# A change to a kernel

A Trainium2 kernel in Tile for eight cores. Each change is traced through the code before it is run; then its result is given, and at the end why.

## The inputs

From the reference program:

~~~python
D_MODEL = 1024
BATCH = 1
SEQ = 512
DEPTH = 1
N_HEADS = 8
N_KV = 2
GQ = N_HEADS // N_KV
HD = 64
Q_WIDTH = N_HEADS * HD
KV_WIDTH = N_KV * HD
WINDOW = 128
BLK = 128
N_FGROUPS = 4
FG_DIM = 128
F_WIDTH = N_FGROUPS * FG_DIM
N_BUCKETS = 32
MAX_DIST = 128
D_FF = 2816
EPS = 1e-6
NEG = -1e30
IN_WIDTH = Q_WIDTH + 2 * KV_WIDTH + F_WIDTH + 2 * D_MODEL
kernel_name = "hybrid_window_gqa_fnet_gated_macaron"
_drawn_inputs = setup_float32
def setup_float32(seed: int = 0) -> dict:
    key = jax.random.key(0)
    ks = jax.random.split(key, 20)
    f32 = jnp.float32
    def w(k, shape, fan_in):
        return jax.random.normal(k, shape, f32) * (fan_in ** -0.5)
    def gain(k, shape):
        return 1.0 + 0.02 * jax.random.normal(k, shape, f32)
    return {
        "x": jax.random.normal(ks[0], (BATCH, SEQ, D_MODEL), f32),
        "g_ffn1": gain(ks[1], (DEPTH, D_MODEL)),
        "w_up1": w(ks[2], (DEPTH, D_MODEL, 2 * D_FF), D_MODEL),
        "w_down1": w(ks[3], (DEPTH, D_FF, D_MODEL), D_FF),
        "g_mix": gain(ks[4], (DEPTH, D_MODEL)),
        "w_in": w(ks[5], (DEPTH, D_MODEL, IN_WIDTH), D_MODEL),
        "b_gate": 0.01 * jax.random.normal(ks[6], (DEPTH, 2 * D_MODEL), f32),
        "sink": 0.5 * jax.random.normal(ks[7], (DEPTH, N_HEADS), f32),
        "rel_bias": 0.5 * jax.random.normal(ks[8], (N_BUCKETS, N_HEADS), f32),
        "w_branch_a": w(ks[9], (DEPTH, Q_WIDTH, D_MODEL), Q_WIDTH),
        "w_branch_b": w(ks[10], (DEPTH, F_WIDTH, D_MODEL), F_WIDTH),
        "w_out": w(ks[11], (DEPTH, D_MODEL, D_MODEL), D_MODEL),
        "g_ffn2": gain(ks[12], (DEPTH, D_MODEL)),
        "w_up2": w(ks[13], (DEPTH, D_MODEL, 2 * D_FF), D_MODEL),
        "w_down2": w(ks[14], (DEPTH, D_FF, D_MODEL), D_FF),
        "g_final": gain(ks[15], (D_MODEL,)),
    }
def setup_float32(seed=0):
    import zlib
    import numpy as np
    out = dict(_drawn_inputs(seed))
    spreads = {}
    factors = {'g_ffn1': 6.11,
     'g_mix': 7.208,
     'b_gate': 64.0,
     'sink': 8.0,
     'g_ffn2': 7.717,
     'g_final': 8.168}
    for name, (base, spread) in spreads.items():
        noise = np.random.default_rng([zlib.crc32(name.encode()), seed]).standard_normal(out[name].shape)
        drawn = base * np.exp(spread * noise) if base else spread * noise
        out[name] = __import__('jax').numpy.asarray(drawn.astype(out[name].dtype))
    for name, factor in factors.items():
        out[name] = (out[name] * factor).astype(out[name].dtype)
    return out
def setup_inputs():
    return {k: jnp.asarray(v).astype(jnp.bfloat16) for k, v in setup_float32(0).items()}
~~~

## The kernel

This version passes the check below.

~~~python
import numpy as np
import ml_dtypes
import concourse.bass as bass
import concourse.tile as tile
from concourse import mybir
BF = mybir.dt.bfloat16
F32 = mybir.dt.float32
F16 = mybir.dt.float16
I32 = mybir.dt.int32
MAGIC = float(0x5F204000)
RS_R1, RS_B, RS_C0, RS_C3 = 2.0172807434242364, -1.3375883791519332, 1.765450589203098, -0.6877953664671215
ACT = mybir.ActivationFunctionType
ALU = mybir.AluOpType
AX = mybir.AxisListType
ENG = mybir.EngineType
ALL = ("core_a", "core_b", "hbm")
EPS = 1e-6
HID = 352
UPW = 2 * HID
def input_shard_spec():
    return {
        "w_down1": (None, ALL, None),
        "w_down2": (None, ALL, None),
        "w_branch_a": (None, None, ALL),
        "w_branch_b": (None, None, ALL),
        "w_out": (None, ALL, None),
    }
def _constants():
    p = np.arange(128)
    ident = np.eye(128)
    ones = np.full((128, 128), 1.0 / 1024)
    sel = (p[:, None] % 16 == np.arange(16)[None, :]).astype(np.float64)
    ang = 2 * np.pi * np.outer(p, p) / 128
    one = np.ones((128, 64))
    epsr = np.zeros((128, 128))
    epsr[0] = np.float32(EPS).astype(ml_dtypes.bfloat16).astype(np.float64)
    epsr[1] = EPS - epsr[0]
    cst = np.concatenate([ident, ones, 0.5 * sel, epsr, one, np.cos(ang), np.sin(ang), ident[::-1]], axis=1)
    s = np.arange(512)
    k1 = np.arange(257)
    k2 = np.arange(1, 256)
    a1 = 2 * np.pi * (np.outer(s, k1) % 512) / 512
    a2 = 2 * np.pi * (np.outer(s, k2) % 512) / 512
    dft = np.concatenate([np.cos(a1), np.sin(a2)], axis=1) / 256.0
    dft = dft.reshape(4, 128, 512).transpose(1, 0, 2).reshape(128, 2048)
    rel = np.arange(512) - 255
    n = np.abs(rel)
    half, max_exact = 16, 8
    n_safe = np.maximum(n, 1).astype(np.float32)
    large = max_exact + (np.log(n_safe / max_exact) / np.log(128 / max_exact) * (half - max_exact)).astype(np.int32)
    large = np.minimum(large, half - 1)
    bucket = (rel > 0).astype(np.int32) * half + np.where(n < max_exact, n, large)
    onehot = np.zeros((33, 512))
    for i in range(512):
        if n[i] <= 128:
            onehot[bucket[i], i] = 1.0
        else:
            onehot[32, i] = -1e30
    bf = lambda a: np.ascontiguousarray(a.astype(np.float32)).astype(ml_dtypes.bfloat16)
    return bf(cst), bf(dft), bf(onehot)
def kernel(tc, ins, outs):
    nc = tc.nc
    out = outs[0]
    cst_np, dft_np, oh_np = _constants()
    cst_d = nc.inline_tensor(cst_np, name="cst_tab")
    dft_d = nc.inline_tensor(dft_np, name="dft_tab")
    oh_d = nc.inline_tensor(oh_np, name="oh_tab")
    sync, act, dve, pe, pool = nc.sync, nc.scalar, nc.vector, nc.tensor, nc.gpsimd
    pid = sync.partition_id()
    from contextlib import ExitStack
    with ExitStack() as es:
        sb = es.enter_context(tc.sbuf_pool(name="sb", bufs=1))
        wk = es.enter_context(tc.sbuf_pool(name="wk", bufs=2))
        dr = es.enter_context(tc.tile_pool(name="dr", bufs=1, space=bass.MemoryType.DRAM))
        psA = es.enter_context(tc.psum_pool(name="psA", bufs=4))
        psD = es.enter_context(tc.psum_pool(name="psD", bufs=2))
        psS = es.enter_context(tc.psum_pool(name="psS", bufs=2))
        def mm_tile():
            return psA.tile([128, 512], F32, name="mm")
        def dn_tile():
            return psD.tile([128, 512], F32, name="dn")
        def sm_tile():
            return psS.tile([128, 512], F32, name="sm")
        xloc = sb.tile([64, 1024], BF, name="xloc")
        cst = sb.tile([128, 464], BF, name="cst")
        trg = sb.tile([128, 384], BF, name="trg")
        ident, ones = cst[:, 0:128], cst[:, 128:256]
        sel50, epsr, one = cst[:, 256:272], cst[0:2, 272:400], cst[0:2, 400:464]
        cosd, sind = trg[:, 0:128], trg[:, 128:256]
        g1b = sb.tile([8, 128], BF, name="g1b")
        gb = sb.tile([24, 128], BF, name="gb")
        gbg = sb.tile([2, 128], BF, name="gbg")
        wu = [sb.tile([128, 8 * UPW + 32], BF, name=f"wu{l}") for l in range(2)]
        wd = [sb.tile([128, 3, 1024], BF, name=f"wd{l}") for l in range(2)]
        wqk = sb.tile([128, 8, 128], BF, name="wqk")
        wvf = sb.tile([128, 8, 128], BF, name="wvf")
        wg = sb.tile([128, 2, 8, 128], BF, name="wg")
        wba = sb.tile([64, 8, 128], BF, name="wba")
        wbb = sb.tile([128, 4, 128], BF, name="wbb")
        wo = sb.tile([128, 1024], BF, name="wo")
        dft = sb.tile([128, 4, 512], BF, name="dft")
        oh = sb.tile([33, 512], BF, name="oh")
        rb = sb.tile([33, 1], BF, name="rb")
        skb = sb.tile([1, 1], BF, name="skb")
        scr = dr.tile([1, 512], BF, name="scr")
        bias = sb.tile([128, 384], BF, name="bias")
        brev = sb.tile([128, 384], BF, name="brev")
        w_in = ins["w_in"][0]
        def UPIECE(l, k, i, gated=False):
            v = wu[l][:, 0 : 8 * UPW].rearrange("p (c k f) -> p c k f", c=8, k=2)
            src = ins["w_up1" if l == 0 else "w_up2"][0].rearrange("(c p) (k f) -> p c k f", p=128, k=2)
            sl = slice(4 * i, 4 * i + 4)
            if gated:
                gate(v[0:1, 4 * i, k, 0:1])
            sync.dma_start(out=v[:, sl, k], in_=src[:, sl, k, bass.ds(pid * HID, HID)])
        def load_down(l, w):
            sync.dma_start(out=wd[l][:, 0:2, :], in_=w[0, 0:256].rearrange("(c p) f -> p c f", p=128))
            sync.dma_start(out=wd[l][0:96, 2, :], in_=w[0, 256:352])
        def load_in(dst, start, n):
            sync.dma_start(out=dst, in_=w_in[:, bass.ds(start, n)].rearrange("(c p) f -> p c f", p=128))
        def gate(t):
            dve.memset(t, 0.0)
        act.dma_start(out=cst[:], in_=cst_d[:, 0:464])
        act.dma_start(out=g1b[:], in_=ins["g_ffn1"][0].rearrange("(c p) -> c p", p=128))
        xr = ins["x"][0].rearrange("(j r) d -> j r d", j=4)
        sync.dma_start(out=xloc[:], in_=xr[:, bass.ds(pid * 16, 16), :])
        UPIECE(0, 0, 0)
        UPIECE(0, 0, 1)
        UPIECE(0, 1, 0)
        def SMALL():
            for i, g in enumerate(("g_mix", "g_ffn2", "g_final")):
                src = ins[g][0] if len(ins[g].shape) == 2 else ins[g][:]
                sync.dma_start(out=gb[8 * i : 8 * i + 8, :], in_=src.rearrange("(c p) -> c p", p=128))
            bg = ins["b_gate"][0].rearrange("(k r p) -> k r p", k=2, p=128)
            sync.dma_start(out=gbg[:], in_=bg[:, bass.ds(pid, 1), :].rearrange("k r p -> (k r) p"))
            sync.dma_start(out=rb[0:32, :], in_=ins["rel_bias"][:, bass.ds(pid, 1)])
            sync.dma_start(out=skb[:], in_=ins["sink"][:, bass.ds(pid, 1)])
            sync.dma_start(out=oh[:], in_=oh_d[:, :])
        def LOADS1():
            gate(wd[0][0:1, 0, 0:1])
            load_down(0, ins["w_down1"])
            load_in(wqk[:, :, 0:64], pid * 64, 64)
            load_in(wqk[:, :, 64:128], (pid // 4) * 64 + 512, 64)
            load_in(wvf[:, :, 0:64], (pid // 4) * 64 + 640, 64)
            load_in(wvf[:, :, 64:128], pid * 64 + 768, 64)
        def GPIECE(k, h):
            gate(wg[0:1, k, 4 * h, 0:1])
            start = pid * 128 + (1280 + 1024 * k)
            src = w_in[:, bass.ds(start, 128)].rearrange("(c p) f -> p c f", p=128)
            sync.dma_start(out=wg[:, k, 4 * h : 4 * h + 4], in_=src[:, 4 * h : 4 * h + 4])
        def BPIECE():
            gate(trg[0:1, 0:1])
            sync.dma_start(out=trg[:], in_=cst_d[:, 464:848])
            sync.dma_start(out=wbb[:], in_=ins["w_branch_b"][0].rearrange("(c p) f -> p c f", p=128))
        def DPIECE(h):
            gate(dft[0:1, 2 * h, 0:1])
            sync.dma_start(out=dft[:, 2 * h : 2 * h + 2].rearrange("p c k -> p (c k)"), in_=dft_d[:, 1024 * h : 1024 * h + 1024])
        def APIECE():
            gate(wba[0:1, 0, 0:1])
            sync.dma_start(out=wba[:], in_=ins["w_branch_a"][0].rearrange("(c p) f -> p c f", p=64))
        def OPIECE():
            gate(wo[0:1, 0:1])
            sync.dma_start(out=wo[:], in_=ins["w_out"][0])
        def WPIECE(h):
            w = ins["w_down2"]
            gate(wd[1][0:1, h, 0:1])
            n = 96 if h == 2 else 128
            sync.dma_start(out=wd[1][0:n, h, :], in_=w[0, h * 128 : h * 128 + n])
        hsrc = [[sb.tile([128, 128], F16, name=f"hs{s}{j}") for j in range(4)] for s in range(3)]
        hall = [[sb.tile([128, 8, 8, 16], F16, name=f"ha{s}{j}") for j in range(4)] for s in range(3)]
        rc = [[sb.tile([128, 1024], BF, name=f"rc{s}{j}") for j in range(4)] for s in range(3)]
        rt = sb.tile([128, 512], BF, name="rt")
        rtall = sb.tile([128, 8, 512], BF, name="rtall")
        ot = [sb.tile([64, 128], BF, name=f"ot{n}") for n in range(4)]
        otall = [sb.tile([64, 8, 128], BF, name=f"oa{n}") for n in range(4)]
        yall = [sb.tile([128, 1024], BF, name=f"yall{j}") for j in range(4)]
        shared = [t[:] for s in range(3) for t in hall[s] + rc[s]] + [rtall[:]] + [t[:] for t in otall] + [t[:] for t in yall]
        cc = es.enter_context(tc.collective(replica_groups=[list(range(8))], shared_outs=shared, sems=36))
        semi = iter(cc.sems)
        def gather(dst, src, pat, dst_ap=None):
            s = next(semi)
            dst_ap = dst[:] if dst_ap is None else dst_ap
            n = cc.remote_dma_broadcast_einops(dst_ap, src, remote_sem=s, repeat=pat)
            cc.wait_inc(s, n, acquire=[dst_ap])
        def gatherh(dst, src):
            gather(dst, src[:], "R p f -> S p R f", dst_ap=dst[:].rearrange("p r c q -> p r (c q)"))
        def scatter(dst, src):
            s = next(semi)
            n = cc.remote_dma_broadcast_einops(dst[:], src[:], remote_sem=s, rearrange="R (S q) f -> S (R q) f")
            cc.wait_inc(s, n, acquire=[dst[:]])
        es.enter_context(tc.manual_schedule(engines={ENG.PE, ENG.Activation, ENG.DVE, ENG.Pool, ENG.SP}))
        gT = sb.tile([128, 34], F32, name="gT")
        xT = sb.tile([128, 8, 64], F32, name="xT")
        dve.memset(wu[0][:, 8 * UPW :], 0.0)
        dve.memset(wu[1][:, 8 * UPW :], 0.0)
        dve.memset(rb[32:33, :], 1.0)
        warm = sb.tile([128, 512], BF, name="warm")
        dve.memset(warm[:], 0.0)
        def rsqrt(m, n, nm):
            y = wk.tile([128, n], F32, name=nm + "y")
            t = wk.tile([128, n], F32, name=nm + "t")
            q = wk.tile([128, n], F32, name=nm + "q")
            dve.tensor_scalar(y[:].bitcast(I32), m.bitcast(I32), -0.5, MAGIC, op0=ALU.mult, op1=ALU.add)
            dve.tensor_tensor(t[:], y[:], y[:], op=ALU.mult)
            dve.tensor_tensor(t[:], t[:], m, op=ALU.mult)
            dve.scalar_tensor_tensor(q[:], t[:], RS_B, t[:], op0=ALU.add, op1=ALU.mult)
            dve.scalar_tensor_tensor(y[:], t[:], RS_R1, y[:], op0=ALU.subtract, op1=ALU.mult)
            dve.scalar_tensor_tensor(y[:], q[:], RS_C0, y[:], op0=ALU.add, op1=ALU.mult)
            return y
        def warmup(n, w=512):
            junk = sm_tile()
            for _ in range(n):
                pe.matmul(junk[:, 0:w], lhsT=warm[:, 0:128], rhs=warm[:, 0:w], start=True, stop=True)
        warmup(7)
        t = sm_tile()
        pe.matmul(t[:, 0:8], lhsT=g1b[:], rhs=ident[0:8, 0:8], start=True, stop=True)
        act.activation(gT[:, 0:8], t[:, 0:8], ACT.Copy, scale=RS_C3)
        x0 = sm_tile()
        for c in range(8):
            pe.matmul(x0[:, c * 16 : c * 16 + 16], lhsT=xloc[0:16, c * 128 : c * 128 + 128], rhs=ident[0:16, 0:16], start=True, stop=True)
        x0v = x0[:, 0:128].rearrange("p (c t) -> p c t", c=8)
        sq00 = sb.tile([128, 8, 16], BF, name="sq00")
        act.activation(sq00[:], x0v, ACT.Square)
        xp = mm_tile()
        for c in range(8):
            pe.matmul(xp[:, c * 64 : c * 64 + 64], lhsT=xloc[:, c * 128 : c * 128 + 128], rhs=ident[0:64, 0:64], start=True, stop=True)
        xpv = xp[:].rearrange("p (c t) -> p c t", c=8)
        sq0 = sb.tile([128, 8, 64], BF, name="sq0")
        act.activation(sq0[:], xpv, ACT.Square)
        act.activation(xT[:], xpv, ACT.Copy)
        g8 = gT[:, 0:8].unsqueeze(2)
        gx00 = sb.tile([128, 8, 16], F32, name="gx00")
        dve.tensor_tensor(gx00[:], x0v, g8.to_broadcast([128, 8, 16]), op=ALU.mult)
        ss0 = sm_tile()
        pe.matmul(ss0[:, 0:16], lhsT=epsr, rhs=one[:, 0:16], start=True, stop=False)
        for c in range(8):
            pe.matmul(ss0[:, 0:16], lhsT=ones, rhs=sq00[:, c, :], start=False, stop=(c == 7))
        rs0 = rsqrt(ss0[:, 0:16], 16, "rn")
        def hput(j, gx, rs):
            dve.tensor_tensor(
                hsrc[0][j][:].rearrange("p (c q) -> p c q", c=8), gx, rs.unsqueeze(1).to_broadcast([128, 8, 16]), op=ALU.mult
            )
            gatherh(hall[0][j], hsrc[0][j])
        hput(0, gx00[:], rs0[:])
        UPIECE(0, 1, 1, gated=True)
        ssp = sm_tile()
        pe.matmul(ssp[:, 0:64], lhsT=epsr, rhs=one, start=True, stop=False)
        for c in range(8):
            pe.matmul(ssp[:, 0:64], lhsT=ones, rhs=sq0[:, c, :], start=False, stop=(c == 7))
        gx0 = sb.tile([128, 8, 64], F32, name="gx0")
        dve.tensor_tensor(gx0[:], xpv, g8.to_broadcast([128, 8, 64]), op=ALU.mult)
        rsr = rsqrt(ssp[:, 0:64], 64, "r0")
        warmup(9)
        for j in range(1, 4):
            hput(j, gx0[:, :, 16 * j : 16 * j + 16], rsr[:, 16 * j : 16 * j + 16])
        LOADS1()
        SMALL()
        xres = [[xT[:, :, 16 * j : 16 * j + 16] for j in range(4)]]
        for s in range(3):
            xres.append([sb.tile([128, 8, 16], F32, name=f"xr{s}{j}")[:] for j in range(4)])
        hid = {}
        gu = {}
        def upmm(l, j, base):
            ha = hall[0 if l == 0 else 2][j]
            t = mm_tile()
            for h in range(3):
                for c in range(8):
                    o = c * UPW + base + h * 128
                    pe.matmul(t[:, h * 128 : h * 128 + 128], lhsT=wu[l][:, o : o + 128], rhs=ha[:, :, c, :], start=(c == 0), stop=(c == 7))
            return t
        def UPA(l, j):
            g = upmm(l, j, 0)
            a = wk.tile([128, 384], F32, name="ag")
            act.activation(a[:], g[:, 0:384], ACT.Silu)
            gu[l, j] = a
        def UPB(l, j):
            a = gu[l, j]
            u = upmm(l, j, HID)
            hd = wk.tile([128, 3, 128], BF, name="hd")
            dve.tensor_tensor(hd[:].rearrange("p h t -> p (h t)"), a[:], u[:, 0:384], op=ALU.mult)
            hid[l, j] = hd
        def evac_rs(s, j, tiles):
            pd = wk.tile([128, 1024], BF, name="pd")
            dve.tensor_copy(pd[:, 0:512], tiles[0][:])
            act.activation(pd[:, 512:1024], tiles[1][:], ACT.Copy)
            scatter(rc[s][j], pd)
        def DOWN(l, j):
            hd = hid[l, j]
            tiles = []
            for half in range(2):
                t = dn_tile()
                for h in range(3):
                    k = 96 if h == 2 else 128
                    pe.matmul(t[:], lhsT=hd[0:k, h, :], rhs=wd[l][0:k, h, half * 512 : half * 512 + 512], start=(h == 0), stop=(h == 2))
                tiles.append(t)
            evac_rs(0 if l == 0 else 2, j, tiles)
        st = {}
        def SUM(s, j):
            t = sm_tile()
            for c in range(8):
                pe.matmul(t[:, c * 16 : c * 16 + 16], lhsT=rc[s][j][:, c * 128 : c * 128 + 128], rhs=sel50, start=True, stop=True)
            x1 = xres[s + 1][j]
            dve.tensor_tensor(x1, t[:, 0:128].rearrange("p (c q) -> p c q", c=8), xres[s][j], op=ALU.add)
            sq = wk.tile([128, 128], BF, name="sq")
            act.activation(sq[:].rearrange("p (c q) -> p c q", c=8), x1, ACT.Square)
            gx = wk.tile([128, 8, 16], F32, name="gx")
            gcol = gT[:, 8 * (s + 1) : 8 * (s + 1) + 8]
            dve.tensor_tensor(gx[:], x1, gcol.unsqueeze(2).to_broadcast([128, 8, 16]), op=ALU.mult)
            st[s, j] = (sq, gx)
        def NORMA(s, j):
            sq, gx = st[s, j]
            t = sm_tile()
            pe.matmul(t[:, 0:16], lhsT=epsr, rhs=one[:, 0:16], start=True, stop=False)
            for c in range(8):
                pe.matmul(t[:, 0:16], lhsT=ones, rhs=sq[:, c * 16 : c * 16 + 16], start=False, stop=(c == 7))
            st["r", s, j] = rsqrt(t[:, 0:16], 16, "rn")
        def NORMB(s, j):
            rs, gx = st["r", s, j], st[s, j][1]
            rsb = rs[:].unsqueeze(1).to_broadcast([128, 8, 16])
            if s < 2:
                dve.tensor_tensor(hsrc[s + 1][j][:].rearrange("p (c q) -> p c q", c=8), gx[:], rsb, op=ALU.mult)
                gatherh(hall[s + 1][j], hsrc[s + 1][j])
            else:
                yT = wk.tile([128, 8, 16], BF, name="yT")
                dve.tensor_tensor(yT[:], gx[:], rsb, op=ALU.mult)
                st["y", j] = yT
        def NORM(s, j):
            NORMA(s, j)
            NORMB(s, j)
        def FIN(j):
            yT = st["y", j]
            yq = wk.tile([16, 1024], BF, name="yq")
            for half in range(2):
                t = dn_tile()
                for c in range(4):
                    pe.matmul(t[0:16, c * 128 : c * 128 + 128], lhsT=yT[:, half * 4 + c, :], rhs=ident, start=True, stop=True)
                if half == 0:
                    dve.tensor_copy(yq[:, 0:512], t[0:16, :])
                else:
                    act.activation(yq[:, 512:1024], t[0:16, :], ACT.Copy)
            gather(yall[j], yq[:], "R q f -> S (R q) f")
            sync.dma_start(out=out[0, 128 * j : 128 * j + 128, :], in_=yall[j][:])
        qT = sb.tile([64, 512], F16, name="qT")
        kT = sb.tile([64, 512], F16, name="kT")
        vf = sb.tile([128, 4, 128], BF, name="vf")
        at = {}
        ga = sb.tile([128, 2, 512], F32, name="ga")
        def ZQ(j):
            ha = hall[1][j]
            t = mm_tile()
            for c in range(8):
                pe.matmul(t[:, 0:128], lhsT=wqk[:, c, :], rhs=ha[:, :, c, :], start=(c == 0), stop=(c == 7))
            sl = slice(128 * j, 128 * j + 128)
            act.activation(qT[:, sl], t[0:64, 0:128], ACT.Copy, scale=0.125)
            dve.tensor_copy(kT[:, sl], t[64:128, 0:128])
        def ZF(j):
            ha = hall[1][j]
            t = mm_tile()
            for c in range(8):
                pe.matmul(t[:, 0:128], lhsT=wvf[:, c, :], rhs=ha[:, :, c, :], start=(c == 0), stop=(c == 7))
            vt = wk.tile([128, 128], BF, name="vft")
            act.activation(vt[:], t[:, 0:128], ACT.Copy)
            at["vt", j] = vt
        def ZV(j):
            t = mm_tile()
            pe.matmul(t[:, 0:128], lhsT=at["vt", j][:], rhs=ident, start=True, stop=True)
            act.activation(vf[:, j, :], t[:, 0:128], ACT.Copy)
        def ZG(j, ks=(0, 1)):
            ha = hall[1][j]
            for k in ks:
                t = mm_tile()
                for c in range(8):
                    pe.matmul(t[:, k * 128 : k * 128 + 128], lhsT=wg[:, k, c, :], rhs=ha[:, :, c, :], start=(c == 0), stop=(c == 7))
                act.activation(ga[:, k, 128 * j : 128 * j + 128], t[:, k * 128 : k * 128 + 128], ACT.Tanh, bias=gT[:, 32 + k : 33 + k], scale=0.5)
        scs = [sb.tile([128, 385], F32, name=f"sc{n}") for n in range(4)]
        pps = [sb.tile([128, 385], BF, name=f"pp{n}") for n in range(4)]
        dgs = [sb.tile([128, 128], BF, name=f"dg{n}") for n in range(4)]
        pts = [sb.tile([128, 384], BF, name=f"pt{n}") for n in range(4)]
        dens = sb.tile([128, 4], F32, name="dens")
        def rng(n):
            lo, hi = max(n - 1, 0), min(n + 2, 4)
            return lo, hi, (hi - lo) * 128, (lo - (n - 1)) * 128
        def SC1(n):
            lo, hi, w, b0 = rng(n)
            t = mm_tile()
            pe.matmul(t[:, 0:w], lhsT=qT[:, n * 128 : n * 128 + 128], rhs=kT[:, lo * 128 : hi * 128], start=True, stop=True)
            sc = scs[n]
            mx = wk.tile([128, 1], F32, name="mx")
            dve.tensor_tensor_reduce(sc[:, 1 : 1 + w], t[:, 0:w], bias[:, b0 : b0 + w], scale=1.0, scalar=sc[:, 0:1], op0=ALU.add, op1=ALU.max, accum_out=mx[:])
            nm = wk.tile([128, 1], F32, name="nm")
            dve.tensor_scalar(nm[:], mx[:], -1.0, None, op0=ALU.mult)
            act.activation(pps[n][:, 0 : 1 + w], sc[:, 0 : 1 + w], ACT.Exp, bias=nm[:], accum_out=dens[:, n : n + 1])
        def SC2(n):
            rd = wk.tile([128, 1], F32, name="rd")
            dve.reciprocal(rd[:], dens[:, n : n + 1])
            dve.tensor_scalar(dgs[n][:], ident, rd[:], None, op0=ALU.mult)
        def PVT(n):
            lo, hi, w, b0 = rng(n)
            t = mm_tile()
            for i in range(hi - lo):
                pe.matmul(t[:, i * 128 : i * 128 + 128], lhsT=pps[n][:, 1 + i * 128 : 129 + i * 128], rhs=dgs[n][:], start=True, stop=True)
            act.activation(pts[n][:, 0:w], t[:, 0:w], ACT.Copy)
        def PVM(n):
            lo, hi, w, b0 = rng(n)
            t = mm_tile()
            for i in range(hi - lo):
                pe.matmul(t[0:64, 0:128], lhsT=vf[:, lo + i, 0:64], rhs=pts[n][:, i * 128 : i * 128 + 128], start=(i == 0), stop=(i == hi - lo - 1))
            dve.tensor_copy(ot[n][:], t[0:64, 0:128])
            gather(otall[n], ot[n][:], "R d t -> S d R t")
        def TABLES():
            t = sm_tile()
            pe.matmul(t[:, 0:2], lhsT=gbg[:], rhs=ident[0:2, 0:2], start=True, stop=True)
            act.activation(gT[:, 32:34], t[:, 0:2], ACT.Copy, scale=0.5)
            t = sm_tile()
            pe.matmul(t[:, 0:24], lhsT=gb[0:24, :], rhs=ident[0:24, 0:24], start=True, stop=True)
            act.activation(gT[:, 8:32], t[:, 0:24], ACT.Copy, scale=RS_C3)
            t = mm_tile()
            pe.matmul(t[0:1, :], lhsT=rb[:], rhs=oh[:], start=True, stop=True)
            bt = sb.tile([1, 512], BF, name="bt")
            act.activation(bt[:], t[0:1, :], ACT.Copy)
            sync.dma_start(out=scr[:], in_=bt[:])
            flat = scr[:].rearrange("a b -> (a b)")
            toep = bass.AP(flat.tensor, flat.offset, [[1, 128], [1, 384]])
            sync.dma_start(out=brev[:], in_=toep)
            one1 = sb.tile([1, 128], BF, name="one1")
            dve.memset(one1[:], 1.0)
            t = sm_tile()
            pe.matmul(t[:, 0:1], lhsT=one1[:], rhs=skb[:], start=True, stop=True)
            for n in range(4):
                dve.tensor_copy(scs[n][:, 0:1], t[:, 0:1])
        def BIAS():
            t = mm_tile()
            pe.matmul(t[:, 0:384], lhsT=trg[:, 256:384], rhs=brev[:], start=True, stop=True)
            dve.tensor_copy(bias[:], t[:, 0:384])
        wcs = sb.tile([128, 2, 8, 128], BF, name="wcs")
        def WFOLD():
            for k, m in ((0, cosd), (1, sind)):
                for h in range(2):
                    t = mm_tile()
                    for r in range(4):
                        pe.matmul(
                            t[64:128, r * 128 : r * 128 + 128],
                            lhsT=m[:, (r % 2) * 64 : (r % 2) * 64 + 64],
                            rhs=wbb[:, 2 * h + r // 2, :],
                            start=True,
                            stop=True,
                        )
                    dst = wcs[64:128, k, 4 * h : 4 * h + 4].rearrange("p g f -> p (g f)")
                    if k == 0:
                        act.activation(dst, t[64:128, :], ACT.Copy)
                    else:
                        dve.tensor_copy(dst, t[64:128, :])
        rd_ps = {}
        def RD(j):
            if j == 0:
                rd_ps[0], rd_ps[1] = dn_tile(), dn_tile()
            for h in range(2):
                t = rd_ps[h]
                pe.matmul(t[64:128, 0:256], lhsT=vf[:, j, 64:128], rhs=dft[:, j, 256 * h : 256 * h + 256], start=(j == 0), stop=(j == 3))
            if j == 3:
                act.activation(rt[64:128, 0:256], rd_ps[0][64:128, 0:256], ACT.Copy)
                dve.tensor_copy(rt[64:128, 256:512], rd_ps[1][64:128, 0:256])
                gather(rtall, rt[64:128, :], "R d t -> S d R t", dst_ap=rtall[64:128])
        yp = sb.tile([128, 257], F32, name="yp")
        yqn = sb.tile([128, 257], F32, name="yqn")
        dve.memset(yqn[:, 0:1], 0.0)
        dve.memset(yqn[:, 256:257], 0.0)
        def YB():
            t1, t2 = mm_tile(), mm_tile()
            for r in range(8):
                pe.matmul(t1[:, 0:257], lhsT=wcs[64:128, 0, r, :], rhs=rtall[64:128, r, 0:257], start=(r == 0), stop=(r == 7))
            dve.tensor_copy(yp[:], t1[:, 0:257])
            for r in range(8):
                pe.matmul(t2[:, 0:255], lhsT=wcs[64:128, 1, r, :], rhs=rtall[64:128, r, 257:512], start=(r == 0), stop=(r == 7))
            act.activation(yqn[:, 1:256], t2[:, 0:255], ACT.Copy)
        def BR(j):
            sl = slice(128 * j, 128 * j + 128)
            t = mm_tile()
            for r in range(8):
                pe.matmul(t[:, 0:128], lhsT=wba[:, r, :], rhs=otall[j][:, r, :], start=(r == 0), stop=(r == 7))
            m1 = wk.tile([128, 128], F32, name="m1")
            m2 = wk.tile([128, 128], F32, name="m2")
            yb = wk.tile([128, 128], F32, name="yb")
            mx = wk.tile([128, 128], BF, name="mxt")
            dve.scalar_tensor_tensor(m1[:], ga[:, 0, sl], 1.0, t[:, 0:128], op0=ALU.add, op1=ALU.mult)
            if j < 2:
                dve.tensor_tensor(yb[:], yp[:, sl], yqn[:, sl], op=ALU.subtract)
            else:
                a, b = 512 - 128 * j, 384 - 128 * j
                dve.tensor_tensor(yb[:], yp[:, a:b:-1], yqn[:, a:b:-1], op=ALU.add)
            dve.scalar_tensor_tensor(m2[:], ga[:, 1, sl], 1.0, yb[:], op0=ALU.add, op1=ALU.mult)
            dve.tensor_tensor(mx[:], m1[:], m2[:], op=ALU.add)
            at["m", j] = mx
        def WO(j):
            tiles = []
            for half in range(2):
                t = dn_tile()
                pe.matmul(t[:], lhsT=at["m", j][:], rhs=wo[:, half * 512 : half * 512 + 512], start=True, stop=True)
                tiles.append(t)
            evac_rs(1, j, tiles)
        UPA(0, 0)
        UPB(0, 0)
        UPA(0, 1)
        UPB(0, 1)
        DOWN(0, 0)
        GPIECE(0, 0)
        UPA(0, 2)
        GPIECE(0, 1)
        UPB(0, 2)
        TABLES()
        SUM(0, 0)
        DOWN(0, 1)
        NORM(0, 0)
        GPIECE(1, 0)
        UPA(0, 3)
        GPIECE(1, 1)
        UPB(0, 3)
        SUM(0, 1)
        DOWN(0, 2)
        NORM(0, 1)
        BPIECE()
        DOWN(0, 3)
        DPIECE(0)
        DPIECE(1)
        ZQ(0)
        SUM(0, 2)
        ZF(0)
        NORMA(0, 2)
        ZG(0, (0,))
        ZG(0, (1,))
        SUM(0, 3)
        NORMB(0, 2)
        APIECE()
        ZQ(1)
        NORMA(0, 3)
        NORMB(0, 3)
        ZF(1)
        ZV(0)
        BIAS()
        RD(0)
        SC1(0)
        ZV(1)
        warmup(1)
        RD(1)
        OPIECE()
        ZF(2)
        ZQ(2)
        ZV(2)
        SC1(1)
        RD(2)
        UPIECE(1, 0, 0, True)
        ZF(3)
        ZQ(3)
        ZV(3)
        SC1(2)
        SC1(3)
        RD(3)
        UPIECE(1, 0, 1, True)
        SC2(0)
        SC2(1)
        PVT(0)
        PVT(1)
        PVM(0)
        PVM(1)
        WFOLD()
        SC2(2)
        SC2(3)
        UPIECE(1, 1, 0, True)
        warmup(1)
        YB()
        PVT(2)
        PVT(3)
        PVM(2)
        PVM(3)
        UPIECE(1, 1, 1, True)
        BR(0)
        ZG(1)
        WO(0)
        BR(1)
        ZG(2)
        WPIECE(0)
        WO(1)
        BR(2)
        ZG(3)
        WO(2)
        WPIECE(1)
        SUM(1, 0)
        BR(3)
        NORM(1, 0)
        WO(3)
        WPIECE(2)
        SUM(1, 1)
        warmup(2)
        NORM(1, 1)
        UPA(1, 0)
        SUM(1, 2)
        NORM(1, 2)
        UPB(1, 0)
        SUM(1, 3)
        NORM(1, 3)
        UPA(1, 1)
        UPB(1, 1)
        DOWN(1, 0)
        UPA(1, 2)
        UPB(1, 2)
        SUM(2, 0)
        DOWN(1, 1)
        NORM(2, 0)
        UPA(1, 3)
        FIN(0)
        UPB(1, 3)
        SUM(2, 1)
        DOWN(1, 2)
        NORM(2, 1)
        DOWN(1, 3)
        FIN(1)
        warmup(2)
        SUM(2, 2)
        warmup(3)
        NORMA(2, 2)
        warmup(2)
        SUM(2, 3)
        NORMB(2, 2)
        warmup(2)
        NORMA(2, 3)
        FIN(2)
        warmup(4)
        NORMB(2, 3)
        FIN(3)
~~~

## The check

Each version is built for the chip and then run in the instruction-level simulator with its race detector on. The run must end, and the outputs must be finite and agree with the reference within bounds. A version can fail by a data race, a semaphore race, a deadlock, NaN or inf, wrong values, a read of memory that it has not written, or a refusal by the build. The simulator fills memory that was never written with NaN and refuses most reads of bytes that still belong to an earlier tile. Tile gives a tile its slot at its first write; tiles of one tag take their slots in the order in which the code first writes them, while other ready work may be reordered; a deadlock over slots is found when the kernel is built.

## Change 1, to the kernel above

~~~diff
--- before.py
+++ after.py
@@ -352,7 +352,7 @@
                 pe.matmul(t[:, 0:128], lhsT=wqk[:, c, :], rhs=ha[:, :, c, :], start=(c == 0), stop=(c == 7))
             sl = slice(128 * j, 128 * j + 128)
             act.activation(qT[:, sl], t[0:64, 0:128], ACT.Copy, scale=0.125)
-            dve.tensor_copy(kT[:, sl], t[64:128, 0:128])
+            act.activation(kT[:, sl], t[64:128, 0:128], ACT.Copy)
         def ZF(j):
             ha = hall[1][j]
             t = mm_tile()
@@ -431,7 +431,7 @@
         def BIAS():
             t = mm_tile()
             pe.matmul(t[:, 0:384], lhsT=trg[:, 256:384], rhs=brev[:], start=True, stop=True)
-            dve.tensor_copy(bias[:], t[:, 0:384])
+            act.activation(bias[:], t[:, 0:384], ACT.Copy)
         wcs = sb.tile([128, 2, 8, 128], BF, name="wcs")
         def WFOLD():
             for k, m in ((0, cosd), (1, sind)):
@@ -465,24 +465,29 @@
         yqn = sb.tile([128, 257], F32, name="yqn")
         dve.memset(yqn[:, 0:1], 0.0)
         dve.memset(yqn[:, 256:257], 0.0)
-        def YB():
-            t1, t2 = mm_tile(), mm_tile()
-            for r in range(8):
-                pe.matmul(t1[:, 0:257], lhsT=wcs[64:128, 0, r, :], rhs=rtall[64:128, r, 0:257], start=(r == 0), stop=(r == 7))
-            dve.tensor_copy(yp[:], t1[:, 0:257])
-            for r in range(8):
-                pe.matmul(t2[:, 0:255], lhsT=wcs[64:128, 1, r, :], rhs=rtall[64:128, r, 257:512], start=(r == 0), stop=(r == 7))
-            act.activation(yqn[:, 1:256], t2[:, 0:255], ACT.Copy)
+        def YBR():
+            ty = [mm_tile(), mm_tile()]
+            tb = [dn_tile(), dn_tile()]
+            for h in range(2):
+                n = 257 - 2 * h
+                for r in range(8):
+                    pe.matmul(ty[h][:, 0:n], lhsT=wcs[64:128, h, r, :], rhs=rtall[64:128, r, 257 * h : 257 * h + n], start=(r == 0), stop=(r == 7))
+                    for k in range(2):
+                        i, q = divmod(2 * r + k, 8)
+                        pe.matmul(tb[h][:, 128 * i : 128 * i + 128], lhsT=wba[:, q, :], rhs=otall[2 * h + i][:, q, :], start=(q == 0), stop=(q == 7))
+                if h == 0:
+                    act.activation(yp[:], ty[0][:, 0:257], ACT.Copy)
+                else:
+                    act.activation(yqn[:, 1:256], ty[1][:, 0:255], ACT.Copy)
+            at["tb"] = tb
         def BR(j):
             sl = slice(128 * j, 128 * j + 128)
-            t = mm_tile()
-            for r in range(8):
-                pe.matmul(t[:, 0:128], lhsT=wba[:, r, :], rhs=otall[j][:, r, :], start=(r == 0), stop=(r == 7))
             m1 = wk.tile([128, 128], F32, name="m1")
+            tbj = at["tb"][j // 2][:, 128 * (j % 2) : 128 * (j % 2) + 128]
+            dve.scalar_tensor_tensor(m1[:], ga[:, 0, sl], 1.0, tbj, op0=ALU.add, op1=ALU.mult)
             m2 = wk.tile([128, 128], F32, name="m2")
             yb = wk.tile([128, 128], F32, name="yb")
             mx = wk.tile([128, 128], BF, name="mxt")
-            dve.scalar_tensor_tensor(m1[:], ga[:, 0, sl], 1.0, t[:, 0:128], op0=ALU.add, op1=ALU.mult)
             if j < 2:
                 dve.tensor_tensor(yb[:], yp[:, sl], yqn[:, sl], op=ALU.subtract)
             else:
@@ -494,10 +499,17 @@
         def WO(j):
             tiles = []
             for half in range(2):
-                t = dn_tile()
+                t = mm_tile()
                 pe.matmul(t[:], lhsT=at["m", j][:], rhs=wo[:, half * 512 : half * 512 + 512], start=True, stop=True)
                 tiles.append(t)
             evac_rs(1, j, tiles)
+        dum = sb.tile([1, 2], F32, name="dum")
+        def EXPLOAD():
+            act.activation(dum[:, 0:1], one[0:1, 0:1], ACT.Exp)
+        def SILULOAD():
+            act.activation(dum[:, 1:2], one[0:1, 0:1], ACT.Silu)
+        def W(n=1):
+            warmup(n)
         UPA(0, 0)
         UPB(0, 0)
         UPA(0, 1)
@@ -505,14 +517,15 @@
         DOWN(0, 0)
         GPIECE(0, 0)
         UPA(0, 2)
+        TABLES()
         GPIECE(0, 1)
         UPB(0, 2)
-        TABLES()
         SUM(0, 0)
         DOWN(0, 1)
         NORM(0, 0)
         GPIECE(1, 0)
         UPA(0, 3)
+        EXPLOAD()
         GPIECE(1, 1)
         UPB(0, 3)
         SUM(0, 1)
@@ -537,44 +550,48 @@
         ZF(1)
         ZV(0)
         BIAS()
-        RD(0)
+        W(2)
+        ZV(1)
         SC1(0)
-        ZV(1)
-        warmup(1)
-        RD(1)
         OPIECE()
+        W()
         ZF(2)
         ZQ(2)
         ZV(2)
+        RD(0)
+        RD(1)
         SC1(1)
-        RD(2)
         UPIECE(1, 0, 0, True)
         ZF(3)
         ZQ(3)
         ZV(3)
+        RD(2)
         SC1(2)
         SC1(3)
+        W()
         RD(3)
         UPIECE(1, 0, 1, True)
         SC2(0)
         SC2(1)
         PVT(0)
         PVT(1)
+        WFOLD()
         PVM(0)
         PVM(1)
-        WFOLD()
         SC2(2)
         SC2(3)
         UPIECE(1, 1, 0, True)
-        warmup(1)
-        YB()
         PVT(2)
         PVT(3)
+        W()
         PVM(2)
         PVM(3)
+        W(2)
         UPIECE(1, 1, 1, True)
+        YBR()
+        ZG(1)
         BR(0)
-        ZG(1)
+        W()
         WO(0)
         BR(1)
         ZG(2)
@@ -586,12 +603,16 @@
         WPIECE(1)
         SUM(1, 0)
         BR(3)
+        SILULOAD()
+        W()
         NORM(1, 0)
         WO(3)
         WPIECE(2)
+        W()
         SUM(1, 1)
-        warmup(2)
+        W(4)
         NORM(1, 1)
+        W(2)
         UPA(1, 0)
         SUM(1, 2)
         NORM(1, 2)
~~~

### Trace

1. Hunks in order.
 - ZQ: the `kT` evacuation moves from DVE to ACT (mm bank, source partitions 64-127, destination 0-63).
 - BIAS: the `bias` evacuation moves to ACT.
 - `YB` becomes `YBR`: two mm tiles `ty`, two dn tiles `tb`; the `yp` copy moves to ACT; the `wba`/`otall` products move here from BR.
 - BR reads slices of `at["tb"]`.
 - WO takes mm tiles instead of dn tiles.
 - New: `dum` [1,2] F32, `EXPLOAD`, `SILULOAD`, `W`.
 - Schedule: TABLES, RD(0..2), SC1(0), WFOLD, YB (now YBR) and ZG(1) move; more warmups (sm tag).

2. ZQ: `act.activation(kT[:, sl], t[64:128, 0:128], ACT.Copy)`. ACT may read PSUM and write SBUF; both sides have 64 partitions starting on quadrant boundaries. The Trainium skill states no ban on input and output starting in different quadrants for ScalarE, so legality rests on the DVE form having the same shift, which proves nothing about ACT; a small residue stays. The F16 output is in SBUF, so the 4-byte PSUM write rule is not involved. Both reads of the bank are now on one queue, ordered after the eight-matmul group by Tile's semaphore.

3. BIAS: ACT reads `t[:, 0:384]` and writes BF `bias`, 128 partitions each side. SC1 reads `bias` on DVE; this is a tracked cross-engine read after write. On ACT the order is ZV(0) copy, BIAS copy, ZV(1) copy, then the Exp of SC1(0), which waits for DVE, which waits for `bias`, already earlier on ACT. There is no cycle.

4. YBR indices. h=0: n=257, `rtall[..., 0:257]`. h=1: n=255, `rtall[..., 257:512]`; `wcs` index h is 0 for cos and 1 for sin. These match the removed YB. For `divmod(2*r+k, 8)`: r=0 gives (0,0),(0,1); r=3 gives (0,6),(0,7); r=4 gives (1,0),(1,1); r=7 gives (1,6),(1,7). With h=0 the moving operands are `otall[0]`, `otall[1]`; with h=1, `otall[2]`, `otall[3]`. BR(j) takes tile j//2, columns 128*(j%2): j=3 reads tile 1, columns 128-255, which is otall[3]. Correct.

5. Do the two groups in one `tb` bank destroy each other? Group i=0 starts at r=0 and ends at r=3, k=1; only then does group i=1 issue `start=(q == 0)`. That first matmul clears the bits of the whole bank but not the data, as the Trainium skill's PSUM page says, and group 0 adds nothing afterwards. Columns 0-127 keep their sums. The interleaved `ty[h]` group is in another pool and so another bank; its bits are untouched.

6. Row tiles: `wba` products contract over partitions 0-63, `wcs` products over 64-127, and these can run concurrently on the array. The PSUM page warns against different row tiles in one bank at once. Here `ty` always belongs to rows 64-127 and `tb` to rows 0-63, in separate banks, so the hazard has no target. Within each matmul both operands share the same partitions: `wba` and `otall` 0-63, `wcs[64:128]` and `rtall[64:128]`.

7. Are all inputs of YBR issued earlier? `otall[2]`, `otall[3]` come from PVM(2), PVM(3), both before YBR. `rtall` comes from RD(3), earlier. WFOLD writes all of `wcs[64:128]`, earlier. The gathers' `wait_inc` with `acquire=[dst_ap]` orders the reads, and on every core the PE work that feeds these sends stands before YBR. No cross-core cycle follows.

8. dn slots (2). DOWN(0,3) takes two, freed by its evacuations. RD(0) takes both and holds them to RD(3), whose copies on ACT and DVE free them. YBR takes both. Can anything want a dn tile before BR(3) frees `tb[1]`? WO now uses `mm_tile()`, so the next dn user is DOWN(1,0), long after BR(3) on every queue. Had WO kept dn tiles, WO(0) would have blocked; the diff changes it.

9. mm slots (4) near the end of mixing: ty0, ty1, then ZG(1) two, WO(0) two, ZG(2) two, WO(1) two. WO(0) reuses ty0/ty1, freed by the ACT copies of `yp` and `yqn`, which need only PE work already issued. WO(0) waits for BR(0) on DVE, which needs `ga` from ZG(0), `tb`, `yp`, `yqn`: all earlier. BR(1) needs ZG(1)'s tanh, ahead of WO(0)'s ACT copy. ZG(2) reuses ZG(1)'s slots. WO(2) and BR(3), which needs ZG(3), follow likewise. No instruction waits on a later one of its queue.

10. Moved attention calls. SC1(0) covers columns 0-255 of `kT`: ZQ(0), ZQ(1) are earlier. SC1(1) needs ZQ(2), printed before it. SC1(2) and SC1(3) follow ZQ(3). RD(0) and RD(1) follow ZV(0), ZV(1); RD(2) follows ZV(2); RD(3) follows ZV(3); flags j==0 and j==3 still bracket the group. `vft` has two slots: ZF(2) comes after ZV(0), ZF(3) after ZV(1), so each old holder is already read.

11. WFOLD before PVM(0): it needs `trg`, `wbb` from BPIECE. Its four mm tiles reuse slots whose readers (SC1, PVT copies) are earlier on ACT and DVE. DVE meets SC2(0), SC2(1), then the two sin copies, then the PVM copies; this order has no backward dependence.

12. TABLES earlier: `gb`, `gbg`, `rb`, `skb`, `oh` are loaded by SMALL, already issued; `rb[32:33]` is set at the beginning. Its `scr` and `brev` DMAs now precede GPIECE(0,1) on sync; `bt` depends on none of that. `gT[:, 8:32]` is still written before SUM(0,0). The `ag` of UPA(0,2) survives to UPB(0,2) with two slots.

13. New activations: `one[0:1, 0:1]` is `cst` partition 0, column 400, holding 1.0, loaded at the start. Exp and Silu give finite values in two bytes-disjoint columns of `dum`, never read. `dum` adds only a few bytes per partition. `W` writes `junk` from `warm`, which is zeroed, and holds an sm slot only until its matmuls end.

14. ACT writing `yp` and `yqn[:, 1:256]`: columns 0 and 256 of `yqn` keep the earlier memsets. BR(2) reads 256 down to 129 and BR(3) 128 down to 1, all written.

15. Ranking: no fault was met. The riskiest access is `tb` with two groups in one bank beside interleaved `ty` matmuls; it is closed by the index `divmod(2 * r + k, 8)`, which makes the groups sequential, and by `t = mm_tile()` in WO, which leaves the dn slots to `tb`. The forecast is that the version passes.

Verdict before the run: it passes the check (chance of passing: 88 in 100).

### Result

The version passed the check.

## Why change 1 passed

A near version read memory that it had not written, or went out of bounds:

~~~text
concourse.bass_interp.WorkerFailure: Worker process crashed during simulation: 1 (exit code 1), 3 (exit code 1), 4 (exit code 1), 5 (exit code 1), 6 (exit code 1), 7 (exit code 1), 8 (exit code 1)
Worker 1 raised RuntimeError: Attempt to read data for sbuf tensor gT_197 (id: 78) accessed memory that's uninitialized
(The other workers' errors are in this exception's `raised`, and on stderr.)
~~~

From that version to this one:

~~~diff
--- before.py
+++ after.py
@@ -473,6 +473,7 @@
                 for r in range(8):
                     pe.matmul(ty[h][:, 0:n], lhsT=wcs[64:128, h, r, :], rhs=rtall[64:128, r, 257 * h : 257 * h + n], start=(r == 0), stop=(r == 7))
-                    for i in range(2):
-                        pe.matmul(tb[h][:, 128 * i : 128 * i + 128], lhsT=wba[:, r, :], rhs=otall[2 * h + i][:, r, :], start=(r == 0), stop=(r == 7))
+                    for k in range(2):
+                        i, q = divmod(2 * r + k, 8)
+                        pe.matmul(tb[h][:, 128 * i : 128 * i + 128], lhsT=wba[:, q, :], rhs=otall[2 * h + i][:, q, :], start=(q == 0), stop=(q == 7))
                 if h == 0:
                     act.activation(yp[:], ty[0][:, 0:257], ACT.Copy)
@@ -517,4 +518,5 @@
         GPIECE(0, 0)
         UPA(0, 2)
+        TABLES()
         GPIECE(0, 1)
         UPB(0, 2)
@@ -522,5 +524,4 @@
         DOWN(0, 1)
         NORM(0, 0)
-        TABLES()
         GPIECE(1, 0)
         UPA(0, 3)
~~~

The place that could most easily break is the moved `TABLES()`. `SUM(s, j)` reads `gcol = gT[:, 8 * (s + 1) : 8 * (s + 1) + 8]`, so `SUM(0, 0)` reads columns 8 to 15. Only `act.activation(gT[:, 8:32], t[:, 0:24], ACT.Copy, scale=RS_C3)` inside `TABLES()` writes them; the first copy fills `gT[:, 0:8]`.

The near version called `TABLES()` after `NORM(0, 0)`, hence after `SUM(0, 0)`, and the simulator reported an uninitialized read of `gT_197`. The message names no instruction, but the `gcol` read in `SUM(0, 0)` is the only read of `gT` beyond columns 0 to 7 that stands before that call. This version calls `TABLES()` between `UPA(0, 2)` and `GPIECE(0, 1)`, before `SUM(0, 0)`. The rule comes from the check: a version fails by a read of memory that it has not written.

The other altered lines remove a second fault, not run to its effect. With `for i in range(2)` both groups were open in one bank: the `start` of i=1 cleared the bits of i=0, so the next product of i=0 would overwrite and lose its r=0 term. That is the Trainium skill's zero-region rule on its PSUM page. Now `i, q = divmod(2 * r + k, 8)` ends the first group, at r=3, before the second opens at r=4.

The trace in hindsight. The forecast was right. Step 12 decided the place the near run exposes: `gT[:, 8:32]` "is still written before SUM(0,0)". Step 5 closed the bank clearing, the fault masked in the near version.

Step 15 ranked `tb` as riskiest, which the near run's message does not concern; the `gT` order was closed in a clause. The simulator pass settles the doubt of step 2 for the build and simulator only: `kT` was accepted from partitions 64 to 127 into 0 to 63 through ACT. Whether the chip agrees is not run.

To carry over. When a setup call such as `TABLES()` is moved, find the first reader of each column range it writes and check that it stays later. When two accumulation groups share one PSUM bank and a quadrant of it, check that the first has ended before the second one's `start`.
